# A change to a kernel

A Trainium2 kernel in Tile. Each change is traced through the code before it is run; then its result is given, and at the end why.

## The inputs

From the reference program:

~~~python
D_MODEL = 1024
BATCH = 1
SEQ = 512
DEPTH = 2
GRID_W = 64
CTX_LEN = 256
RWKV_WIDTH = D_MODEL // 2
HEAD_DIM = 64
RWKV_HEADS = RWKV_WIDTH // HEAD_DIM
LORA_W = 64
LORA_A = 64
LORA_G = 128
DECAY_SCALE = 0.606531
GN_EPS = 6.4e-4
RWKV_COLS = 3 * RWKV_WIDTH + 2 * LORA_W + 2 * LORA_A + LORA_G
RWKV_SPLITS = (RWKV_WIDTH, 2 * RWKV_WIDTH, 3 * RWKV_WIDTH, 3 * RWKV_WIDTH + LORA_W, 3 * RWKV_WIDTH + 2 * LORA_W,
               3 * RWKV_WIDTH + 2 * LORA_W + LORA_A, 3 * RWKV_WIDTH + 2 * LORA_W + 2 * LORA_A)
HYENA_WIDTH = D_MODEL // 2
HYENA_COLS = 3 * HYENA_WIDTH
FILTER_BANDS = 16
FILTER_EMB = 1 + 2 * FILTER_BANDS
FILTER_HIDDEN = 64
HYENA_MIN_DECAY = math.log(1e-2) / 1.5
HYENA_MAX_DECAY = math.log(1e-2) / 0.3
GATE_COLS = 2 * D_MODEL
PROJ_COLS = RWKV_COLS + HYENA_COLS + GATE_COLS
N_EXPERTS = 16
N_GROUPS = 4
EXPERTS_PER_GROUP = N_EXPERTS // N_GROUPS
TOP_K = 2
D_EXPERT = D_MODEL
MOE_BLOCK = 128
ALPHA = (2 * DEPTH) ** 0.25
LN_EPS = 1e-5
~~~

The reference program's inputs, by name, type and shape:

~~~text
x: float32 [1, 512, 1024]
c: float32 [1, 1024]
ctx: float32 [1, 256, 1024]
c_ctx: float32 [1024]
w_mod: float32 [2, 1024, 6144]
b_mod: float32 [2, 6144]
w_in: float32 [2, 1024, 5504]
rwkv_mu: float32 [2, 1920]
rwkv_w0: float32 [2, 2, 512]
rwkv_w2: float32 [2, 2, 64, 512]
rwkv_a0: float32 [2, 2, 512]
rwkv_a2: float32 [2, 2, 64, 512]
rwkv_g2: float32 [2, 128, 512]
rwkv_k_k: float32 [2, 512]
rwkv_k_a: float32 [2, 512]
rwkv_r_k: float32 [2, 512]
rwkv_lnx_g: float32 [2, 512]
rwkv_lnx_b: float32 [2, 512]
hy_conv_w: float32 [2, 3, 1536]
hy_conv_b: float32 [2, 1536]
hy_f_w1: float32 [2, 33, 64]
hy_f_b1: float32 [2, 64]
hy_f_w2: float32 [2, 64, 64]
hy_f_b2: float32 [2, 64]
hy_f_w3: float32 [2, 64, 64]
hy_f_b3: float32 [2, 64]
hy_f_wout: float32 [2, 64, 512]
hy_freq: float32 [2, 64]
hy_bias: float32 [2, 512]
w_branch: float32 [2, 2, 512, 1024]
w_out: float32 [2, 1024, 1024]
ln_g: float32 [2, 2, 1024]
ln_b: float32 [2, 2, 1024]
w_router: float32 [1024, 16]
router_bias: float32 [16]
w_gate: float32 [2, 16, 1024, 1024]
w_up: float32 [2, 16, 1024, 1024]
w_down: float32 [2, 16, 1024, 1024]
~~~

## The kernel

This version passes the check below. Parts that the changes do not touch are left out, as marked.

~~~python
import math
from contextlib import ExitStack
import numpy as np
import concourse.bass as bass
from concourse import mybir
F32 = mybir.dt.float32
F32R = mybir.dt.float32r
I32 = mybir.dt.int32
AF = mybir.ActivationFunctionType
ALU = mybir.AluOpType
AX = mybir.AxisListType
PSUM = bass.MemoryType.PSUM
DRAM = bass.MemoryType.DRAM
DS = 0.606531
ALPHA = 4.0 ** 0.25
LN_EPS = 1e-5
GN_EPS = 6.4e-4
NTOK, NCTX, NLAT = 768, 256, 512
CAPS = ([256] + [192] * 4 + [128] * 8 + [64] * 3, [256] + [128] * 8 + [64] * 7)
TURN = ([(0, 15, 14), (1, 13), (2, 5), (3, 6), (4, 7), (8,), (9,), (10,), (11,), (12,)],
        [(0, 15, 14), (1,), (13,), (2,), (12,), (3,), (11,), (4,), (10,), (5,), (6,), (7,), (8,), (9,)])
COMB = (0, 2, 4), (2, 4)
ACT_BUFS = 5
GATES, NPI, NPM = (10, 6), (1, 1), (3, 3)
MODS = (0, 1, 2, 3), ()
RAWB, GSB = (3, 4), (2, 2)
# ... lines 27 to 42 left out
NOVF = (most_overflow(CAPS[0], 2 * NTOK, NTOK), most_overflow(CAPS[1], 2 * NLAT, NLAT))
NSB = tuple(sum(-(-c // 128) for c in caps) for caps in CAPS)
P_BMOD, P_MU, P_W0, P_A0, P_KK, P_KA, P_RK, P_CW, P_CB, P_HB, P_LG, P_LB = 0, 48, 63, 71, 79, 83, 87, 91, 127, 139, 143, 147
NPAR = 151
IO_BLK, IO_THR, IO_TOK, IO_UP, IO_CAP = 256, 320, 328, 336, 464
CON_COLS = (("ident", 128), ("maskR", 384), ("scan", 512), ("cols", 6), ("i16", 256), ("bones", 128), ("sel4", 2))
def perm_channels():
    out = []
    for jp in range(2):
        for hf in range(2):
            for m in range(2):
                h = 2 * (2 * jp + m) + (1 - hf)
                out += list(range(64 * h, 64 * h + 64))
    return np.array(out)
# ... lines 57 to 70 left out
def shape_constants():
    C = {}
# ... lines 73 to 88 left out
    C["sel4"] = np.tile(np.concatenate([np.eye(2), np.eye(2), np.zeros((28, 2))], 0), (4, 1))
# ... lines 90 to 123 left out
class Rwkv:
    def __init__(self, tc, nc, C, pools, emit_ctx=True):
        self.tc, self.nc, self.C = tc, nc, C
        self.pools = pools
        self.emit_ctx = emit_ctx
    RING = 2
    AHEAD = 1
    CD = 0
    def ring(self, pool, i):
        for d in range(2):
            self.PT[d, i] = pool.tile([128, 8, 65], F32, name=f"P{d}{i}", tag=f"P{d}{i}")
            self.TT[d, i] = pool.tile([128, 2, 4, 2, 192], F32, name=f"T{d}{i}", tag=f"T{d}{i}")
    def setup(self):
        pool = self.pools['st']
        for i in range(1, self.RING):
            self.ring(pool, i)
        self.W = pool.tile([128, 16, 32], F32, name="W", tag="W")
        self.Us = [pool.tile([128, 2, 2, 4, 192], F32, name=f"U{i}", tag=f"U{i}") for i in range(self.RING)]
        self.PB, self.SB = [[pool.tile([128, 4, 128], F32, name=f"{n}{d}", tag=f"{n}{d}") for d in range(2)] for n in ("PB", "SB")]
    def fill(self, d, i):
        nc, C = self.nc, self.C
        nc.gpsimd.memset(self.PT[d, i][:, :, 0 if d == 0 else 64], 1.0)
        t = self.TT[d, i]
        idn = lambda h: C['ident'][64*h:64*h+64, None, None, 64*h:64*h+64].to_broadcast([64, 2, 4, 64])
        nc.scalar.copy(t[0:64, :, :, 0, 0:64], idn(0))
        nc.scalar.copy(t[64:128, :, :, 1, 128:192], idn(1))
        if not self.emit_ctx:
            nc.gpsimd.memset(t[64:128, :, :, 0, 64:128], 0.0)
            nc.gpsimd.memset(t[0:64, :, :, 1, 64:128], 0.0)
    def zeros(self):
        ms = self.nc.gpsimd.memset
        for d in range(2):
            for t in (self.PB[d], self.SB[d]):
                ms(t[0:64, :, 64:128], 0.0)
                ms(t[64:128, :, 0:64], 0.0)
        ms(self.W[:, :, 16:32], 0.0)
        if not self.emit_ctx:
            for t in self.Us:
                ms(t[0:64, :, :, :, 64:128].rearrange("p d c j x -> p (d c j) x"), 0.0)
                ms(t[64:128, :, :, :, 0:64].rearrange("p d c j x -> p (d c j) x"), 0.0)
    def front(self, B, d, i):
# ... lines 165 to 170 left out
        rkk = w.tile([128, 3, 4, 128], F32, name="rkk", tag="rkk")
        nc.sync.dma_start(rkk, C['rkk'][pr])
        rT, kT, kkT = rkk[:, 0], rkk[:, 1], rkk[:, 2]
        tw = w.tile([128, 4, 128], F32, name="tw", tag="tw")
        ta = w.tile([128, 4, 128], F32, name="ta", tag="ta")
        for (dst, wt, src, b) in ((tw, C['w2'], C['lw'], C['w0h']), (ta, C['a2'], C['la'], C['a0h'])):
            ps = pl['psl'].tile([128, 4, 128], F32, name="psl", tag="psl")
# ... lines 178 to 188 left out
        P = self.PT[d, i % self.RING]
        o = 1 if d == 0 else 0
        nc.scalar.activation(P[:, :, o:o+64], cum, AF.Exp, scale=-DS/2)
        iP = w.tile([128, 4, 128], F32, name="iP", tag="iP")
# ... lines 193 to 195 left out
        def jct(ap):
            return ap.rearrange("p j (c t) -> p j c t", t=64)
        def od(ap):
            return ap if d == 0 else ap[:, :, :, ::-1]
        TT = self.TT[d, i % self.RING]
        T = [TT[:, c] for c in range(2)]
# ... lines 202 to 211 left out
        kkiP, kiP, g, an = w.tile([128, 4, 128], F32, name="kkiP", tag="kkiP"), iP, w.tile([128, 4, 128], F32, name="g", tag="g"), ta
# ... lines 213 to 223 left out
    def back(self, B, d, i):
        nc, C, pl = self.nc, self.C, self.pools
        emit = self.emit_ctx or B['pr'][d] >= 2
        U, T, K2 = B['U'], B['T'][d], B['K2'][d]
        kE, kO = (slice(0, 64), slice(64, 128)) if i < self.RING else (slice(0, 128), slice(0, 128))
        for c in range(2):
            for jp in range(2):
                pE = pl['psm'].tile([128, 2, 256], F32, name="pE", tag="psm")
                pO = pl['psm'].tile([128, 2, 256], F32, name="pO", tag="psm")
                for jj in range(2):
                    j = 2*jp + jj
                    lE = K2[kE, c, j, 0]; lO = K2[kO, c, j, 1]
                    if emit:
                        nc.tensor.matmul(pE[:, jj, 0:192], lE, T[c][kE, j, 0, :], start=True, stop=True)
                        nc.tensor.matmul(pO[:, jj, 0:192], lO, T[c][kO, j, 1, :], start=True, stop=True)
                    else:
                        v3 = lambda ap: ap.rearrange("p (b t) -> p b t", t=64)[:, ::2, :]
                        nc.tensor.matmul(v3(pE[:, jj, 0:192]), lE, v3(T[c][kE, j, 0, :]), start=True, stop=True)
                        nc.tensor.matmul(v3(pO[:, jj, 0:192]), lO, v3(T[c][kO, j, 1, :]), start=True, stop=True)
                js = slice(2*jp, 2*jp+2)
                M = C['maskR'][:, d]
                b4 = lambda ap: ap.rearrange("p j (b t) -> p j b t", t=64)
                pE4 = pE.rearrange("p j (b t) -> p j b t", t=64); pO4 = pO.rearrange("p j (b t) -> p j b t", t=64)
                Ud = U[:, d, c]
                T4 = T[c].rearrange("p j h (b t) -> p j h b t", t=64)
                nc.scalar.copy(Ud[0:64, js, 0:64], pE[0:64, :, 0:64])
                nc.scalar.copy(T[c][64:128, js, 0, 0:64], pE[64:128, :, 0:64])
                nc.scalar.copy(Ud[64:128, js, 64:128], pO[64:128, :, 128:192])
                nc.scalar.copy(T[c][0:64, js, 1, 128:192], pO[0:64, :, 128:192])
                if emit:
                    me = M[:, 1:3].rearrange("p b t -> p (b t)")[:, None, :]; mo = M[:, 0:2].rearrange("p b t -> p (b t)")[:, None, :]
                    nc.vector.tensor_tensor(Ud[0:64, js, 64:192], pE[0:64, :, 64:192], me[0:64].to_broadcast([64, 2, 128]), ALU.mult)
                    nc.vector.tensor_tensor(T[c][64:128, js, 0, 64:192], pE[64:128, :, 64:192], me[64:128].to_broadcast([64, 2, 128]), ALU.mult)
                    nc.vector.tensor_tensor(T[c][0:64, js, 1, 0:128], pO[0:64, :, 0:128], mo[0:64].to_broadcast([64, 2, 128]), ALU.mult)
                    m1 = M[:, None, 1, :]; m0 = M[:, None, 0, :]
                    nc.vector.tensor_tensor(Ud[64:128, js, 0:64], pO[64:128, :, 64:128], m1[64:128].to_broadcast([64, 2, 64]), ALU.mult)
                    nc.vector.tensor_tensor(Ud[64:128, js, 128:192], pO[64:128, :, 0:64], m0[64:128].to_broadcast([64, 2, 64]), ALU.mult)
                else:
                    m0 = M[:, None, 0, :]
                    lo, hi = slice(0, 64), slice(64, 128)
                    for (dst, src, ps_) in ((Ud[0:64, js, 128:192], pE[0:64, :, 128:192], lo), (T[c][64:128, js, 0, 128:192], pE[64:128, :, 128:192], hi),
                                            (T[c][0:64, js, 1, 0:64], pO[0:64, :, 0:64], lo), (Ud[64:128, js, 128:192], pO[64:128, :, 0:64], hi)):
                        nc.vector.tensor_tensor(dst, src, m0[ps_].to_broadcast([64, 2, 64]), ALU.mult)
    def inverse(self, B):
        nc, C, pl = self.nc, self.C, self.pools
        U = B['U']
# ... lines 270 to 273 left out
        def fv(flat, off, dims):
            return bass.AP(tensor=flat.tensor, offset=flat[:, off:].offset, ap=[list(flat.ap[0])] + [[s, n] for s, n in dims])
        flat = lambda t: t.rearrange("p a b -> p (a b)")
        D = ip.tile([128, 16, 16], F32, name="D", tag="D")
        for i in range(2):
            S = ip.tile([128, 16, 32], F32, name="S", tag="S", bufs=2)
# ... lines 280 to 288 left out
        X = ip.tile([128, 16, 16], F32, name="X", tag="X")
        Df, Xf = flat(D), flat(X)
        tt(Xf, Df, C['i16'], ALU.add)
        tmp = ip.tile([128, 512], F32, name="tmp", tag="tmp")
        Tv = ip.tile([128, 64], F32, name="Tv", tag="Tv")
# ... lines 294 to 313 left out
        XF = ip.tile([128, 16, 32], F32, name="XF", tag="S", bufs=2)
        for a in range(2):
            nc.scalar.activation(XF[:, :, 16 * a:16 * a + 16], X, AF.Copy, scale=cols[:, 4 + a:5 + a])
        Z = ip.tile([128, 16, 32], F32, name="Z", tag="Z")
        nc.vector.transpose(Z.rearrange("p h (a t) -> p t h a", a=2), XF)
        ZT = ip.tile([128, 16, 32], F32, name="ZT", tag="ZT")
        nc.vector.transpose(ZT, Z)
        W = self.W
        psm = pl['psi']
        half = lambda h: slice(64 * h, 64 * h + 64)
        def psi(n, name):
            t = [psm.tile([128, 16, n], F32, name=name, tag=f"psi{h}") for h in range(pl['npi'])]
            return [t[0], t[-1]]
# ... lines 327 to 342 left out
        ZT = ip.tile([128, 16, 32], F32, name="ZT", tag="ZT")
        nc.vector.transpose(ZT, Z)
        WT = ip.tile([128, 16, 32], F32, name="WT", tag="S", bufs=2)
# ... lines 346 to 363 left out
    def new(self, n):
        fp = n
        bp = (1 - n) if n < 2 else 5 - (n - 2)
        return dict(T={}, P={}, K2={}, pr=(fp, bp))
    def load_V(self, d, chunk, R):
        nc, C = self.nc, self.C
        V = C['Vr' if d else 'Vd'][chunk]
        nc.sync.dma_start(R[64:128, :, 0, :], V[64:128])
        nc.sync.dma_start(R[0:64, :, 1, :], V[0:64])
    def start(self):
        nc = self.nc
        self.R = {}
        for d, ch in ((0, 0), (1, 3)):
            R = self.pools['R'].tile([128, 4, 2, 64], F32, name=f"R{d}", tag=f"R{d}")
            nc.vector.memset(R[0:64, :, 0, :], 0.0)
            nc.vector.memset(R[64:128, :, 1, :], 0.0)
            self.load_V(d, ch, R)
            self.R[d] = R
        self.seen = set()
    def order(self, d):
        return list(range(12)) if d == 0 else [3, 2, 1, 0] + list(range(11, 3, -1))
    def chain(self, B, step, n):
        nc, C, pl = self.nc, self.C, self.pools
        for d in range(2):
# ... lines 388 to 392 left out
            R = self.R[d]; T = B['T'][d][c]; U = B['U'][:, d, c]; P = B['P'][d]
# ... lines 394 to 396 left out
            pA = pl['psC'].tile([128, 2, 4, 64], F32, name="pA", tag=f"cA{x}")
            pB = pl['psC'].tile([128, 4, 128], F32, name="pB", tag=f"cB{x}")
# ... lines 399 to 403 left out
            PB, SB = self.PB[d], self.SB[d]
            for h in range(2):
                nc.scalar.copy(PB[hs[h], :, hs[h]], pA[hs[h], 0])
            last = pos == 11
            for j in range(4):
                for h in range(2):
                    for q in range(2):
                        if emit or q == h:
                            mm(pB[hs[q], j, hs[h]], T[:, j, h, ct[h][1 + q]], R[:, j, h],
                               start=(j == 0 and (h == 0 or not emit)), stop=False, skip_group_check=True)
            for j in range(4):
                for h in range(2):
                    mm(pA[hs[h], 1, j], U[:, j, 128:192], PB[:, j, hs[h]], start=True, stop=True)
            for h in range(2):
                nc.scalar.copy(SB[hs[h], :, hs[h]], pA[hs[h], 1])
            for j in range(4):
                if emit:
                    mm(pB[:, j], U[:, j, 0:128], SB[:, j], start=False, stop=(j == 3), skip_group_check=True)
                else:
                    for h in range(2):
                        mm(pB[hs[h], j, hs[h]], U[:, j, hs[h]], SB[:, j, hs[h]], start=False, stop=(j == 3 and h == 1), skip_group_check=True)
            pE, pO = pB[:, :, lo], pB[:, :, hi]
            if not last:
                Rn = pl['R'].tile([128, 4, 2, 64], F32, name=f"R{d}", tag=f"R{d}")
                self.load_V(d, seq[pos+1], Rn)
                li = 64 if d == 0 else 0
                Pv = P.rearrange("p (j c) t -> p j c t", c=2)[:, :, c, li:li+1]
                nc.vector.tensor_tensor(Rn[0:64, :, 0, :], pE[0:64], Pv[0:64].to_broadcast([64, 4, 64]), ALU.mult)
                nc.vector.tensor_tensor(Rn[64:128, :, 1, :], pO[64:128], Pv[64:128].to_broadcast([64, 4, 64]), ALU.mult)
                self.R[d] = Rn
            if emit:
                Y = C['Y'][:, chunk if self.emit_ctx else chunk - 4]
                if chunk in self.seen:
                    nc.vector.tensor_tensor(Y[64:128], pE[64:128], Y[64:128], ALU.add)
                    nc.vector.tensor_tensor(Y[0:64], pO[0:64], Y[0:64], ALU.add)
                else:
                    nc.scalar.copy(Y[64:128], pE[64:128])
                    nc.scalar.copy(Y[0:64], pO[0:64])
                    self.seen.add(chunk)
    def early(self):
        pool, ms = self.pools['hi'], self.nc.gpsimd.memset
        self.PT, self.TT = {}, {}
        self.ring(pool, 0)
        self.K2 = [pool.tile([128, 2, 4, 2, 2, 64], F32, name=f"K2{i}", tag=f"K2{i}") for i in range(2)]
        self.nk2 = 0
        self.B = [self.new(n) for n in range(6)]
        for d in range(2):
            self.fill(d, 0)
            self.front(self.B[0], d, 0)
            t = self.K2[d]
            ms(t[64:128, :, :, 0].rearrange("p c j q x -> p (c j) (q x)"), 0.0)
            ms(t[0:64, :, :, 1].rearrange("p c j q x -> p (c j) (q x)"), 0.0)
    def run(self):
        self.setup()
        B = self.B
        for n in range(6):
            B[n]['U'] = self.Us[n % self.RING]
        self.start()
        for n in range(6):
            for d in range(2):
                if d == 0 and n:
                    self.front(B[n], 1, n)
                elif d == 1 and n < 5:
                    self.front(B[n + 1], 0, n + 1)
                if n == 0 and d == 0:
                    self.zeros()
                if n == 0:
                    for i in range(1, self.RING):
                        self.fill(d, i)
                self.back(B[n], d, n)
                if d == 0 and n:
                    self.chain2(B[n - 1], n - 1)
            self.inverse(B[n])
    def chain2(self, B, n):
        for step in range(2):
            self.chain(B, step, n)
def f32(ap):
    return ap.bitcast(F32)
class Kern:
    def __init__(self, tc, A, dbg=None):
        self.tc, self.nc, self.A = tc, tc.nc, A
        self.dbg = dbg or {}
        self.stop = self.dbg.get("stop")
    def hilo(self, hi, lo, src):
        self.nc.scalar.copy(hi, src)
        self.nc.vector.tensor_tensor(lo, src, f32(hi), ALU.subtract)
    def mm3(self, out, lh, ll, rh, rl, first, last):
        mm = self.nc.tensor.matmul
        mm(out, lh, rh, start=first, stop=False)
        mm(out, lh, rl, start=False, stop=False)
        mm(out, ll, rh, start=False, stop=last)
    def dump(self, name, ap):
        if name in self.A:
            self.nc.sync.dma_start(self.A[name], ap)
    def run(self):
        with ExitStack() as st:
            self.g = st.enter_context(self.tc.tile_pool(name="glob", bufs=1))
            self.dr = st.enter_context(self.tc.tile_pool(name="dr", bufs=1, space=DRAM))
            self.setup()
            for l in range(2):
                self.layer(l)
                if self.stop and self.stop[1] == l:
                    break
    def gt(self, shape, name, dtype=F32):
        return self.g.tile(shape, dtype, name=name, tag=name)
    def dt_(self, shape, name, dtype=F32):
        return self.dr.tile(shape, dtype, name=name, tag=name)
    def setup(self):
        nc, A = self.nc, self.A
        self.C = C = {}
        cc = self.gt([128, 8, 2], "cc")
        nc.sync.dma_start(cc, A["cc"])
        par = self.gt([128, 2, NPAR], "par")
        nc.scalar.dma_start(par, A["par"].rearrange("l p n -> p l n"))
        con = self.gt([128, A["con"].shape[1]], "con")
        nc.scalar.dma_start(con, A["con"])
        o = 0
        for k, n in CON_COLS:
            C[k] = con[:, o:o + n]
            o += n
        C["maskR4"] = C["maskR"].rearrange("p (d b t) -> p d b t", d=2, b=3)
        self.par, self.dpar = [], []
        for l in range(2):
            p = par[:, l]
            d = self.gt([128, 43], f"dpar{l}")
            ts = nc.vector.tensor_scalar
            ts(d[:, 0:15], p[:, P_MU:P_MU + 15], -1.0, 1.0, ALU.mult, ALU.add)
            ts(d[:, 15:31], p[:, P_W0:P_W0 + 16], 0.5, None, ALU.mult)
            ts(d[:, 31:35], p[:, P_KA:P_KA + 4], -0.5, 1.0, ALU.mult, ALU.add)
            ts(d[:, 35:39], p[:, P_KA:P_KA + 4], 0.5, None, ALU.mult)
            ts(d[:, 39:43], p[:, P_KA:P_KA + 4], -1.0, 2.0, ALU.mult, ALU.add)
            self.par.append(p)
            self.dpar.append(d)
        self.c32 = self.gt([128, 8, 32], "c32")
        nc.vector.memset(self.c32, 0.0)
        nc.scalar.activation(self.c32[:, :, 0:2], cc, AF.Silu)
        self.modT = [self.gt([128, 16, 2], f"modT{l}") for l in range(2)]
        self.modrow = [self.dt_([2, 6144], f"modrow{l}") for l in range(2)]
        self.rkk = self.dt_([6, 128, 3, 4, 128], "rkk")
        self.Vd = self.dt_([12, 128, 4, 64], "Vd")
        self.Vr = self.dt_([12, 128, 4, 64], "Vr")
        self.bvd = self.dt_([128, 4, NTOK], "bvd")
# ... lines 546 to 553 left out
    def layer(self, l):
# ... lines 555 to 557 left out
        with ExitStack() as st:
            self.mix_st, self.lora_st = st.enter_context(ExitStack()), st.enter_context(ExitStack())
            self.mix = self.mix_st.enter_context(tc.tile_pool(name="mix", bufs=1, side="right"))
            self.lora = self.lora_st.enter_context(tc.tile_pool(name="lora", bufs=1, side="right"))
            with ExitStack() as s2:
                self.project(l, s2)
            if self.stop == ("B", l):
                return
            with ExitStack() as s2:
                self.rwkv(l, s2)
            if self.stop == ("C", l):
                return
            with ExitStack() as s2:
                self.merge(l, s2, st)
            if self.stop == ("D", l):
                return
            with ExitStack() as s2:
                self.moe(l, s2)
    def zero_overflow(self, pool):
        nc = self.nc
        zero = pool.tile([128, 512], F32, name="zero", tag="zero")
# ... lines 579 to 588 left out
    def mod(self, l, n, wr, sm, acc_, small, kk, dma, tag="mraw"):
        nc, C, A = self.nc, self.C, self.A
        acc = acc_()
        for k0 in range(0, 8, kk):
            raw = wr.tile([128, kk, 512], F32, name="mraw", tag=tag)
# ... lines 594 to 597 left out
        row = sm.tile([128, 512], F32, name="mrow", tag="mrow")
# ... lines 599 to 609 left out
        else:
            nc.tensor.matmul(p[0:2], C["sel4"], row, start=True, stop=True)
            b2 = sm.tile([2, 512], F32, name="mb", tag="mb")
# ... lines 613 to 617 left out
    def project(self, l, st):
# ... lines 619 to 621 left out
        pool = lambda name, bufs, **kw: st.enter_context(tc.tile_pool(name=name, bufs=bufs, **kw))
# ... lines 623 to 626 left out
        xin = s_in.enter_context(tc.tile_pool(name="xin", bufs=2))
        ps = pool("bps", 2, space=PSUM)
        s_pq = ExitStack()
        pq = s_pq.enter_context(tc.tile_pool(name="bpq", bufs=2, space=PSUM))
        if l == 0:
            mr, ms = (s_in.enter_context(tc.tile_pool(name=n, bufs=b)) for n, b in (("mraw", 4), ("msm", 1)))
            for i, n in enumerate((0, 2, 1, 3)):
                self.mod(0, n, mr, ms, lambda: pq.tile([128, 512], F32, name="hz", tag="hz"),
                         lambda: pq.tile([128, 512], F32, name="pq", tag="pq"), 4, (nc.sync, nc.scalar)[i % 2])
        self.lw = self.lora.tile([128, NTOK], F32, name="lw", tag="lw")
        self.la = self.lora.tile([128, NTOK], F32, name="la", tag="la")
        self.w2 = self.lora.tile([128, 512], F32, name="w2", tag="w2")
        self.a2 = self.lora.tile([128, 512], F32, name="a2", tag="a2")
        xh = xp.tile([128, 8, NTOK], F32R, name="xh", tag="xh")
        xl = xp.tile([128, 8, NTOK], F32R, name="xl", tag="xl")
        for s, tbs in ((1, (0, 1)), (0, (2, 3, 4, 5))):
            xb = {}
            for tb in tbs:
                xb[tb] = xin.tile([128, 1024], F32, name="xb", tag="xb", bufs=4)
# ... lines 646 to 648 left out
            for k in range(8):
                p = ps.tile([128, 512], F32, name="pl", tag="pl")
                for i, tb in enumerate(tbs):
                    nc.tensor.transpose(p[:, 128 * i:128 * i + 128], xb[tb][:, 128 * k:128 * k + 128], C["ident"])
                t = xin.tile([128, 512], F32, name="xt", tag="xt")
# ... lines 654 to 662 left out
        sr = s_rkv.enter_context(tc.tile_pool(name="bsr", bufs=2, side="right"))
        s_hp = ExitStack()
        tabs = {}
        def tables():
            hp = s_hp.enter_context(tc.tile_pool(name="hy", bufs=1))
            for g in segl:
                for nm in (("dftl", "idftl"), ("dftc", "idftc"))[g["s"]]:
                    shp = list(A[nm].shape)
                    hi, lo = (hp.tile(shp, F32R, name=nm + q, tag=nm + q) for q in "hl")
                    hs = shp[2] * shp[1] // 2
                    f_ = lambda t: t.rearrange("p k f -> p (k f)")
                    for q in range(2):
                        S = slice(q * hs, q * hs + hs)
                        tr = sg.tile([128, NTOK], F32, name="kk", tag="kk")
# ... lines 677 to 685 left out
        def mod_pools(*bufs):
            mp["p"] = [s_mod.enter_context(tc.tile_pool(name=q, bufs=b)) for q, b in zip(("gmr", "gms"), bufs)]
        def mod():
            self.mod(*next(todo), *mp["p"], lambda: pq.tile([128, 512], F32, name="hz", tag="hz"),
                     lambda: pq.tile([128, 512], F32, name="pq", tag="pq"), 2, nc.sync)
# ... lines 691 to 694 left out
        def step():
            f = next(steps, None)
            if f:
                f()
        def block(b, ctx):
            raw = wr.tile([128, 8, 128], F32, name="raw", tag="raw")
            (nc.sync if b % 2 == 0 else nc.scalar).dma_start(raw, A["w_in"][l, b])
            hi = wh.tile([128, 8, 128], F32R, name="hi", tag="hi")
            lo = wh.tile([128, 8, 128], F32R, name="lo", tag="lo")
            self.hilo(hi, lo, raw)
            pl = ps.tile([128, 512], F32, name="pl", tag="pl")
            px = ps.tile([128, 256], F32, name="px", tag="px") if ctx else None
            L, X = slice(256, 768), slice(0, 256)
# ... lines 708 to 720 left out
        def shift(b, pl, px, dst):
# ... lines 722 to 728 left out
            for p0, p1 in zip(cuts, cuts[1:]):
                P = slice(p0, p1)
# ... lines 731 to 742 left out
        def conv(h, pl, px, dst):
            cw = lambda i: par[:, P_CW + 12 * i + h:P_CW + 12 * i + h + 1]
            cb = par[:, P_CB + h:P_CB + h + 1]
            for p, a, n in ((pl, 256, 512), (px, 0, 256)):
                if p is None:
                    continue
                nc.scalar.activation(dst[:, a:a + n], p, AF.Identity, scale=cw(1), bias=cb)
                stt(dst[:, a + 1:a + n], p[:, 0:n - 1], cw(0), dst[:, a + 1:a + n], ALU.mult, ALU.add)
                stt(dst[:, a:a + n - 1], p[:, 1:n], cw(2), dst[:, a:a + n - 1], ALU.mult, ALU.add)
        T = slice(0 if on else 256, 768)
        segs = ((256, 512), (0, 256)) if on else ((256, 512),)
        full = ((256, 512), (0, 256))
        st_tile = lambda name: sg.tile([128, NTOK], F32, name=name, tag=name)
        for b, dst, fn in ((12, self.lw, AF.Tanh), (13, self.la, None), (14, st_tile("v"), AF.Sigmoid)):
# ... lines 757 to 759 left out
            if fn is not None:
                S = slice(0 if cx else 256, 768)
# ... lines 762 to 764 left out
        for j in range(4):
# ... lines 766 to 774 left out
            for a, n in full:
                p = pq.tile([128, 512], F32, name="pq", tag="pq")
# ... lines 777 to 786 left out
            tf, tb = (sr.tile([128, NTOK], F32, name=q, tag=q) for q in ("tf", "tb"))
            for d, dst in ((0, tf), (1, tb)):
                for a, n in segs:
                    p = pq.tile([128, 512], F32, name="pq", tag="pq")
# ... lines 791 to 797 left out
            rb = sr.tile([128, 128], F32, name="rb", tag="rb")
            nc.vector.tensor_scalar(rb, C["bones"], par[:, P_RK + j:P_RK + j + 1], None, ALU.mult)
            for a, n in segs:
                p = pq.tile([128, 512], F32, name="pq", tag="pq")
# ... lines 802 to 807 left out
            for rev, dd in ((False, self.Vd), (True, self.Vr)):
                vt = sr.tile([128, NTOK], F32, name="vt", tag="vt", bufs=1)
                if rev:
                    vr = sr.tile([128, NTOK], F32, name="vr", tag="vr", bufs=1)
                    nc.scalar.copy(vr, v[:, ::-1])
                for a, n in full:
                    p = pq.tile([128, 512], F32, name="pq", tag="pq")
# ... lines 815 to 829 left out
        hq = s_hy.enter_context(tc.tile_pool(name="hyq", bufs=1))
        for j in range(4):
# ... lines 832 to 837 left out
            for g in segl:
# ... lines 839 to 842 left out
                F = hq.tile([128, 3, 384], F32, name="F", tag="F", bufs=2)
                nc.scalar.dma_start(F[:, :, :hw], self.Fd[l][s][j])
                zf = hq.tile([128, 2, 256], F32, name="zf", tag="zf")
# ... lines 846 to 848 left out
                zh = hq.tile([128, 4, 128], F32R, name="zh", tag="zh")
                zl = hq.tile([128, 4, 128], F32R, name="zl", tag="zl")
                p = pq.tile([128, 4, 128], F32, name="hz", tag="hz")
# ... lines 852 to 855 left out
                Z = []
                for e in range(2):
                    p = pq.tile([128, 512], F32, name="hz", tag="hz")
# ... lines 859 to 862 left out
                Y, t1 = (hq.tile([128, 2, 384], F32, name=q, tag=q, bufs=1) for q in ("Y", "t1"))
# ... lines 864 to 869 left out
                yh = hq.tile([128, 6, 128], F32R, name="yh", tag="yh", bufs=1)
                yl = hq.tile([128, 6, 128], F32R, name="yl", tag="yl", bufs=1)
                for e in range(2):
                    p = pq.tile([128, 4, 128], F32, name="hz", tag="hz")
# ... lines 874 to 876 left out
                p = pq.tile([128, 2, 256], F32, name="hz", tag="hz")
                if s == 0:
# ... lines 879 to 882 left out
                    od = hq.tile([128, 256], F32, name="od", tag="od", bufs=1)
# ... lines 884 to 898 left out
        if GATES[l] < 16:
            self.s_gx = ExitStack()
            gx = self.s_gx.enter_context(tc.tile_pool(name="gx", bufs=1, side="right"))
            self.gx = gx.tile([128, 8, 768 - T.start], F32, name="gx", tag="gx")
# ... lines 903 to 924 left out
    def xsrc(self, l, tb):
        if l == 0:
            return self.A["ctx"][128 * tb:128 * tb + 128] if tb < 2 else self.A["x"][128 * (tb - 2):128 * (tb - 2) + 128]
        return self.xd[tb]
    def rwkv_early(self, l):
        C, tc = self.C, self.tc
        st = self.rw_st = ExitStack()
        pool = lambda name, bufs, **kw: st.enter_context(tc.tile_pool(name=name, bufs=bufs, side="right", **kw))
        pools = dict(hi=pool("rhi", 1), w=pool("rw", 1), psm=pool("rpm", NPM[l], space=PSUM), psl=pool("rpl", 1, space=PSUM))
        dp = self.dpar[l]
        c = dict(rkk=self.rkk, Vd=self.Vd, Vr=self.Vr, lw=self.lw, la=self.la, w2=self.w2, a2=self.a2, w0h=dp[:, 15:23], a0h=dp[:, 23:31],
                 ka0=dp[:, 31:35], ka1=dp[:, 35:39], ident=C["ident"], maskR=C["maskR4"], scan=C["scan"], cols=C["cols"], i16=C["i16"])
        self.rw = Rwkv(tc, self.nc, c, pools, emit_ctx=self.ctx_on)
        self.rw.early()
    def rwkv(self, l, st):
# ... lines 940 to 943 left out
        pool = lambda name, bufs, s=st, **kw: s.enter_context(tc.tile_pool(name=name, bufs=bufs, **kw))
# ... lines 945 to 948 left out
        Y = self.Y = rw.C["Y"] = self.mix.tile([128, 12 - T0 // 64, 4, 64], F32, name="Y", tag="Y")
# ... lines 950 to 954 left out
        for j in range(GATES[l], 16):
            raw = []
            for h in range(2):
                raw.append(gr.tile([128, 4, 128], F32, name="raw", tag="raw", bufs=RAWB[l]))
                nc.sync.dma_start(raw[h], A["w_in"][l, 27 + j][:, 4 * h:4 * h + 4])
            for a, n in segs:
                p = gp.tile([128, 512], F32, name="gp", tag="gp")
                for k in range(8):
                    nc.tensor.matmul(p[:, :n], raw[k // 4][:, k % 4], self.gx[:, k, a - T0:a - T0 + n], start=k == 0, stop=k == 7)
                gs = gr.tile([128, 512], F32, name="gs", tag="gs", bufs=GSB[l])
# ... lines 965 to 975 left out
        self.m = yp.tile([128, 8, NTOK], F32, name="m", tag="m")
        s_gq = ExitStack()
        gq = pool("gq", 1, s_gq, side="right")
        gs, gb = (gq.tile([128, 4, NTOK], F32, name=q, tag=q) for q in ("gs", "gb"))
# ... lines 980 to 983 left out
        g2 = sg.tile([128, 4, 128], F32, name="g2", tag="wb")
# ... lines 985 to 991 left out
        def norm(sl, q):
            y = Y[:, slice(sl.start - T0 // 64, sl.stop - T0 // 64, sl.step)]
            sq = spare[:, 512 * q:512 * q + 512].rearrange("p (n j x) -> p n j x", n=2, j=4)
            mu, va = (sg.tile([128, 2, 4], F32, name=q, tag=q) for q in ("mu", "va"))
# ... lines 996 to 1009 left out
        for b in range(4):
            for a, n in segs:
                p = self.pb.tile([128, 512], F32, name="pb", tag="pb")
                S = slice(a, a + n)
# ... lines 1014 to 1022 left out
        for jp in range(2):
            for cg in range(0 if on else 1, 3):
                p = ps.tile([128, 4, 128], F32, name="pt", tag="pt")
# ... lines 1026 to 1040 left out
    def operand(self, pool, k, name):
        return [pool.tile([128, k, NTOK], F32R, name=name + q, tag=name + q) for q in "hl"]
    def branch(self, l, i, sg):
# ... lines 1044 to 1047 left out
        for db in range(8):
            w = sg.tile([128, 4, 128], F32, name="wb", tag="wb")
            nc.sync.dma_start(w, A["w_branch"][l, db][:, i])
            hi, lo = (sg.tile([128, 4, 128], F32R, name=q, tag=q) for q in ("hi", "lo"))
            self.hilo(hi, lo, w)
            gt = sg.tile([128, NTOK], F32, name="gt", tag="gt")
            nc.sync.dma_start(gt[:, T0:], self.gd[8 * i + db][:, T0:])
            for a, n in ((256, 512), (0, 256)) if self.ctx_on else ((256, 512),):
                S = slice(a, a + n)
                p = self.pb.tile([128, 512], F32, name="pb", tag="pb")
# ... lines 1058 to 1067 left out
    def merge(self, l, st, outer):
        nc, C, A, tc = self.nc, self.C, self.A, self.tc
        on = self.ctx_on
        pool = lambda s, name, bufs, **kw: s.enter_context(tc.tile_pool(name=name, bufs=bufs, **kw))
# ... lines 1072 to 1078 left out
        wr, wh = pool(s_mg, "oraw", 2), pool(s_mg, "ohl", 4)
        with ExitStack() as s2:
            self.branch(l, 0, pool(s2, "dst", 2))
        self.yp_st.close()
        self.mix_st.close()
        self.xp = outer.enter_context(tc.tile_pool(name="xs", bufs=1, side="right"))
        self.xs = self.xp.tile([128, 6, 1024], F32, name="xs", tag="xs")
        if l == 0 and MODS[0]:
            self.mm_st = ExitStack()
            self.mm = [self.mm_st.enter_context(tc.tile_pool(name=q, bufs=b, side="right")) for q, b in (("mmr", 3), ("mms", 1))]
# ... lines 1089 to 1092 left out
        for s in ((0, 1) if on else (0,)):
            for ch in (2, 3, 4):
                rows[s, ch] = rp.tile([128, 1024], F32, name=f"row{s}{ch}", tag=f"row{s}{ch}")
                nc.scalar.dma_start(rows[s, ch], self.mrow(l, s, ch))
        lng, lnb = (rp.tile([128, 1024], F32, name=q, tag=q) for q in ("lng", "lnb"))
        nc.scalar.dma_start(lng, A["ln_g"][l, 0][None, :].to_broadcast([128, 1024]))
        nc.scalar.dma_start(lnb, A["ln_b"][l, 0][None, :].to_broadcast([128, 1024]))
        wrt = rp.tile([128, 8, 16], F32, name="wrt", tag="wrt")
# ... lines 1101 to 1106 left out
        for s in ((0, 1) if on else (0,)):
            t = sg.tile([128, 1024], F32, name="h_", tag="h_")
# ... lines 1109 to 1113 left out
        def load(h, q):
            w = wr.tile([128, 2, 512], F32, name="wo", tag="wo")
            nc.sync.dma_start(w, A["w_out"][l, 256 * q:256 * q + 256, 512 * h:512 * h + 512].rearrange("(k p) f -> p k f", p=128))
            oh = wh.tile([128, 2, 512], F32R, name="oh", tag="oh")
            ol = wh.tile([128, 2, 512], F32R, name="ol", tag="ol")
            self.hilo(oh, ol, w)
            return oh, ol
        def product(p, tb, q, w):
            K = slice(128 * tb, 128 * tb + 128)
            for i in range(2):
                k = 2 * q + i
                self.mm3(p, mh[:, k, K], ml[:, k, K], w[0][:, i], w[1][:, i], k == 0, k == 7)
        def evacuate(p, tb, h):
            H = slice(512 * h, 512 * h + 512)
            t = sg.tile([128, 512], F32, name="t", tag="t")
            tt(t, p, rows[1 if tb < 2 else 0, 2][:, H], ALU.mult)
            stt(self.xs[:, tb, H], self.xs[:, tb, H], ALPHA, t, ALU.mult, ALU.add)
        p = {tb: po.tile([128, 512], F32, name="po", tag="po") for tb in tbs}
# ... lines 1132 to 1138 left out
        for tb in tbs:
            p = po.tile([128, 512], F32, name="po", tag="po")
# ... lines 1141 to 1146 left out
            h_ = sg.tile([128, 1024], F32, name="h_", tag="h_")
# ... lines 1148 to 1150 left out
            hT = sg.tile([128, 8, 128], F32, name="hT", tag="hT")
            for q in range(2):
                p = ps.tile([128, 4, 128], F32, name="ph", tag="ph")
# ... lines 1154 to 1157 left out
            p = ps.tile([128, 16], F32, name="plg", tag="plg")
# ... lines 1159 to 1165 left out
        if l == 0 and MODS[0]:
            for n in MODS[0]:
                self.mod(1, n, *self.mm, lambda: po.tile([128, 512], F32, name="po", tag="po"),
                         lambda: ps.tile([128, 512], F32, name="ph", tag="ph"), 4, nc.sync)
# ... lines 1170 to 1174 left out
    def mrow(self, l, s, ch):
        r = self.modrow[l][s, 1024 * ch:1024 * ch + 1024]
        return r[None, :].to_broadcast([128, 1024])
    def moments(self, sg, src):
        nc = self.nc
        bs = sg.tile([128, 2, 6], F32, name="bs", tag="bs")
        for h in range(2):
            nc.vector.bn_stats(bs[:, h], src[:, 512 * h:512 * h + 512])
        ag = sg.tile([128, 2], F32, name="ag", tag="ag")
        nc.vector.bn_aggr(ag, bs)
        rs = sg.tile([128, 2], F32, name="rs", tag="rs")
        nc.vector.tensor_scalar(rs[:, 0:1], ag[:, 1:2], LN_EPS, None, ALU.add)
        nc.vector.reciprocal(rs[:, 0:1], rs[:, 0:1])
        nc.scalar.activation(rs[:, 0:1], rs[:, 0:1], AF.Sqrt)
        return ag[:, 0:1], rs[:, 0:1]
    def normalise(self, sg, dst, src):
        mu, rs = self.moments(sg, src)
        nm = sg.tile([128, 1], F32, name="nm", tag="nm")
        self.nc.vector.tensor_scalar(nm, mu, rs, -1.0, ALU.mult, ALU.mult)
        self.nc.scalar.activation(dst, src, AF.Identity, bias=nm, scale=rs)
    def filter_steps(self, l, ps):
        return [f for s in range(2 if l == 0 else 1) for f in self.filter_steps1(l, s, ps)]
    def filter_steps1(self, l, s, ps):
# ... lines 1198 to 1205 left out
        pool = lambda st, name, bufs: v[st].enter_context(tc.tile_pool(name=name, bufs=bufs))
        bank = lambda: ps.tile([128, 512], F32, name="hz", tag="hz")
        def start():
            one = pool("st", "f1", 1)
            v["fh"], v["fl"] = (one.tile([128, nb, 512], F32R, name=q, tag=q) for q in ("fh", "fl"))
            v["rn"] = one.tile([128, 4], F32, name="rn", tag="rn")
            v["F"] = pool("st", "fF", 2)
            f2 = v["f2"] = pool("s2", "f2", 1)
            v["h"] = f2.tile([33, n], F32, name="ze", tag="ze")
            nc.sync.dma_start(v["h"], A["zemb"][:, ho:ho + n])
            fw = v["fw"] = f2.tile([64, 3, 64], F32, name="fw", tag="fw")
# ... lines 1217 to 1219 left out
            v["fo"] = f2.tile([64, 512], F32, name="fo", tag="fo")
            nc.sync.dma_start(v["fo"], A["hy_f_wout"][l])
            v["fb"] = f2.tile([64, 4], F32, name="fb", tag="fb")
            nc.sync.dma_start(v["fb"], A["fvec"][l])
            v["ones"] = f2.tile([128, 2], F32, name="ones", tag="ones")
            nc.vector.memset(v["ones"], 1.0)
        def mlp(i):
# ... lines 1227 to 1229 left out
            K = 33 if i == 0 else 64
            h = f2.tile([64, n], F32, name=f"hn{i}", tag="hn", bufs=2)
            q = f2.tile([64, n], F32, name="q", tag="q")
# ... lines 1233 to 1242 left out
        def taps():
            f2 = v["f2"]
            pn = ps.tile([128, 512], F32, name="pq", tag="pq")[:, 0:8 * nb].rearrange("p (c b o) -> p c b o", c=4, o=2)
            for b in range(nb):
                dec = f2.tile([128, 512], F32, name="dec", tag="dec", bufs=2)
# ... lines 1248 to 1258 left out
        def part(q):
# ... lines 1260 to 1262 left out
            tr, th, tl = (v["w"].tile([128, nb, hw], d, name=x, tag=x) for x, d in (("tr", F32), ("th", F32R), ("tl", F32R)))
            nc.scalar.dma_start(tr, A[tab][:, :, q * hw:q * hw + hw])
            self.hilo(th, tl, tr)
            for c in range(4):
                p = bank()[:, :hw]
                K = slice(128 * c, 128 * c + 128)
                for b in range(nb):
                    self.mm3(p, fh[:, b, K], fl[:, b, K], th[:, b], tl[:, b], b == 0, b == nb - 1)
                F = v["F"].tile([128, hw], F32, name="F", tag="F")
# ... lines 1272 to 1284 left out
    def route_setup(self):
        nc, A = self.nc, self.A
        R = self.rt = lambda shape, name, dt=F32: self.xp.tile(shape, dt, name=name, tag=name)
# ... lines 1288 to 1297 left out
    def route(self, t0, t1):
# ... lines 1299 to 1301 left out
        Q = lambda shape, name: self.rt(shape, f"{name}.{t0}")
# ... lines 1303 to 1316 left out
        G = 4 * nb
# ... lines 1318 to 1358 left out
    def moe(self, l, st):
        nc, C, A, tc = self.nc, self.C, self.A, self.tc
        on = self.ctx_on
        pool = lambda s, name, bufs, **kw: s.enter_context(tc.tile_pool(name=name, bufs=bufs, **kw))
# ... lines 1363 to 1368 left out
        NB = nsb + novf
        rt = pool(st, "rt", 1, side="right")
        wr = pool(st, "eraw", 5)
        R = lambda shape, name, dt=F32: rt.tile(shape, dt, name=name, tag=name)
# ... lines 1373 to 1385 left out
        with ExitStack() as s2:
            tp = pool(s2, "rtmp", 1)
            ps = pool(s2, "rps", 1, space=PSUM)
            Q = lambda shape, name: tp.tile(shape, F32, name=name, tag=name)
# ... lines 1390 to 1392 left out
            pt = ps.tile([128, nb, 16], F32, name="pt", tag="pt")
            nc.tensor.matmul(pt.rearrange("p b e -> p (b e)"), self.on1, b2, start=True, stop=True)
            pc = ps.tile([128, nb, 16], F32, name="pc", tag="pc")
# ... lines 1396 to 1463 left out
            pi = ps.tile([128, NB], F32, name="pi", tag="pi")
            for i in range(2):
# ... lines 1466 to 1470 left out
                for b in range(nb):
                    nc.tensor.matmul(pi, o1[:, b], o2[:, b], start=(i + b == 0), stop=(i == 1 and b == nb - 1))
            nc.vector.tensor_copy(idx, pi)
            nc.vector.tensor_copy(nov, sp[:, 31:32])
# ... lines 1475 to 1487 left out
        with ExitStack() as s2:
            P = dict(wh=pool(s2, "ehl", 5), x=pool(s2, "ex", 2), a=pool(s2, "ea", 2), pg=pool(s2, "epg", 2, space=PSUM), wr=wr)
# ... lines 1490 to 1499 left out
            def ahead(g):
                for r in groups[g]:
                    xs[r] = self.gather(P, units[r])
            for g, ranks in enumerate(groups):
# ... lines 1504 to 1507 left out
                for c in range(6):
                    if c == 4 and g + 1 < len(groups):
                        ahead(g + 1)
                    for e in todo:
# ... lines 1512 to 1514 left out
            with tc.For_i(0, n_over, 1) as i:
                ev = nc.sync.value_load(oex[0:1, bass.ds(i, 1)], min_val=0, max_val=15)
                ci = P["x"].tile([128, 1], I32, name="ci", tag="ci")
# ... lines 1518 to 1522 left out
        with ExitStack() as s2:
            sg = pool(s2, "cst", 2, side="right")
            blocks, y = range(b0, 6), {}
            for i in range(2):
                for tb in blocks:
                    y[tb, i] = sg.tile([128, 1024], F32, name=f"y{i}", tag=f"y{i}", bufs=6)
                    nc.gpsimd.indirect_dma_start(out=y[tb, i], out_offset=None, in_=self.yd[0:128 * NB],
                                                 in_offset=bass.IndirectOffsetOnAxis(ap=slot[:, i, tb:tb + 1], axis=0))
            if l == 0 and MODS[1]:
                mps = pool(s2, "mps", 2, space=PSUM)
                for n in MODS[1]:
                    self.mod(1, n, wr, sg, *(lambda q=q: mps.tile([128, 512], F32, name=q, tag=q) for q in ("ma", "mb")), 4, nc.sync, "raw")
            for tb in blocks:
# ... lines 1536 to 1551 left out
                nc.sync.dma_start(self.xd[tb] if l == 0 else A["out"][128 * (tb - 2):128 * (tb - 2) + 128], b)
                if l == 0 and f"d_x2" in A:
                    nc.sync.dma_start(A["d_x2"][:, tb], b)
    def gather(self, P, units):
        nc = self.nc
        xs = []
        for rows, idx, out in units:
            xg = P["x"].tile([128, 1024], F32, name="xg", tag="xg")
            nc.gpsimd.indirect_dma_start(out=xg[0:rows], out_offset=None, in_=self.hd, in_offset=bass.IndirectOffsetOnAxis(ap=idx, axis=0))
            t, part, n = self.transposed(P, rows, lambda k: xg[0:rows, 128 * k:128 * k + 128], "x", len(units) > 1 or rows == 128)
            for q in range(n):
                part(q)
            xs.append(t)
        return xs
    def transposed(self, P, rows, src, name, split):
        n = 4
        if split:
            t = P["x"].tile([128, 8, 2, rows], F32R, name=name, tag=name + str(rows), bufs=2 if rows == 128 else 1)
        else:
            t = P["x"].tile([128, 8, rows], F32, name=name, tag=name + "f", bufs=2)
        def part(q):
            p = P["pg"].tile([128, n, rows], F32, name="pt", tag="pt")
            for i in range(n):
                self.nc.tensor.transpose(p[:, i], src(n * q + i), self.C["ident"][0:rows, 0:rows])
            K = slice(n * q, n * q + n)
            if split:
                self.hilo(t[:, K, 0], t[:, K, 1], p)
            else:
                self.nc.scalar.copy(t[:, K], p)
        return t, part, 8 // n
    def expert(self, l, P, ev, units, xs):
# ... lines 1583 to 1585 left out
        def chunk(c, ops, after):
            acc = [P["pg"].tile([128, 512], F32, name="acc", tag="acc", bufs=6) for u in units]
            for s2 in range(2):
                raw = P["wr"].tile([128, 4, 512], F32, name="raw", tag="raw")
                nc.sync.dma_start(raw, A["w_exp"][l, bass.ds(ev, 1), c, :, 4 * s2:4 * s2 + 4].rearrange("o p k f -> p (o k) f"))
                for s in range(2):
# ... lines 1592 to 1598 left out
                    hi = P["wh"].tile([128, 2, 512], F32R, name="hi", tag="hi")
                    lo = P["wh"].tile([128, 2, 512], F32R, name="lo", tag="lo")
                    self.hilo(hi, lo, src)
                    for (rows, _, _), a, op in zip(units, acc, ops):
                        for i in range(2):
                            f1, e1 = f and i == 0, e and i == 1
                            if rows == 128:
                                self.mm3(a, op[:, k + i, 0], op[:, k + i, 1], hi[:, i], lo[:, i], f1, e1)
# ... lines 1607 to 1616 left out
        def total(rows, a):
            if rows == 128:
                return a
            t = P["a"].tile([64, 512], F32, name="sum", tag="y", bufs=3)
            nc.scalar.copy(t, a[64:128])
            tt(t, a[0:64], t, ALU.add)
            return t
        act = {}
        parts = [self.transposed(P, rows, lambda k, u=u: act[u][:, 128 * (k % 4):128 * (k % 4) + 128], "a", split) for u, (rows, _, _) in enumerate(units)]
        def gate(g):
            for u, (rows, _, _) in enumerate(units):
                act[u] = P["a"].tile([128, 512], F32, name="act", tag="act", bufs=ACT_BUFS)[0:rows]
                nc.scalar.activation(act[u], total(rows, g[u]), AF.Silu)
        def up(h):
            def f(acc):
                for u, (rows, _, _) in enumerate(units):
                    tt(act[u], total(rows, acc[u]), act[u], ALU.mult)
                    parts[u][1](h)
            return f
        def down(h):
            def f(acc):
                for u, (rows, _, out) in enumerate(units):
                    H = slice(512 * h, 512 * h + 512)
                    y = total(rows, acc[u])
                    if rows == 128:
                        y = P["a"].tile([128, 512], F32, name="y", tag="y", bufs=3)
                    if l == 1:
                        tt(y, acc[u] if rows == 128 else y, self.grow[0:rows, H], ALU.mult)
                    elif rows == 128:
                        nc.scalar.copy(y, acc[u])
                    nc.scalar.dma_start(out[:, H], y)
# ... lines 1648 to 1656 left out
    def flush(self):
        f, self.after = self.after, None
        if f:
            f()
_NAMES = ["x", "ctx", "cc", "par", "w_mod", "b_mod", "w_in", "w2", "a2", "g2", "w_branch", "w_out", "ln_g", "ln_b", "w_router", "router_bias",
          "w_exp", "hy_f_w1", "hy_f_w2", "hy_f_w3", "hy_f_wout", "fvec"]
def layout(inputs):
    I = {k: np.asarray(v) for k, v in inputs.items()}
    a = np.ascontiguousarray
    D = {}
# ... lines 1667 to 1696 left out
def kernel(**inputs):
# ... lines 1698 to 1702 left out
    for k, v in {**layout(inputs), **shape_constants()}.items():
        arrays["in_" + k] = v
        A[k] = nc.dram_tensor("in_" + k, v.shape, mybir.dt.from_np(v.dtype), kind="ExternalInput").ap()
    A["out"] = nc.dram_tensor("out_0", (NLAT, 1024), F32, kind="ExternalOutput").ap()
    with tile.TileContext(nc) as tc:
        Kern(tc, A).run()
    r = run_bass_kernel_spmd(nc, [arrays], core_ids=[0])
    return r.results[0]["out_0"].reshape(1, NLAT, 1024)
~~~

## The check

Each version is built for the chip and then run in the instruction-level simulator with its race detector on. The run must end, and the outputs must be finite and agree with the reference within bounds. A version can fail by a data race, a semaphore race, a deadlock, NaN or inf, wrong values, a read of memory that it has not written, or a refusal by the build. The simulator fills memory that was never written with NaN and refuses most reads of bytes that still belong to an earlier tile. Tile gives a tile its slot at its first write; tiles of one tag take their slots in the order in which the code first writes them, while other ready work may be reordered; a deadlock over slots is found when the kernel is built. The race detector takes semaphore waits and drains, with what follows from them, as order. Queue order serves between TensorE's matmuls and transposes, except in the row-tile case below; on another engine it does not order a compute instruction's write after an earlier compute instruction's read, whatever the distance. It also counts as data races, when nothing orders them, two engines on one PSUM bank and 32-partition quadrant, reads included; two matmuls from different row tiles of one tiling mode into one bank and quadrant; and two Pool instructions in which different Q7 cores both read or both write the same 16 partitions, the cores being counted from each operand's start partition. A wait on an engine's compute instruction covers its earlier compute instructions. Most reads of SBUF or PSUM bytes last written under another tensor's name are refused, padding included.

## Change 1, to the kernel above

~~~diff
--- before.py
+++ after.py
@@ -472,7 +472,8 @@
                         self.fill(d, i)
                 self.back(B[n], d, n)
                 if d == 0 and n:
-                    self.chain2(B[n - 1], n - 1)
+                    with self.tc.high_priority(offset=1500):
+                        self.chain2(B[n - 1], n - 1)
             self.inverse(B[n])
     def chain2(self, B, n):
         for step in range(2):
~~~

### Trace

1. The diff has one hunk, in `Rwkv.run`. `self.chain2(B[n - 1], n - 1)` moves, unaltered, under `with self.tc.high_priority(offset=1500):`. No operand, shape, tag, pool or engine is altered. What changes is the scheduling rank of the instructions in `chain`: DMAs into `R{d}`, matmuls into `cA{x}` and `cB{x}`, copies to `PB`/`SB`, and writes of `Rn` and `Y`. The context manager emits no instruction in the printed text.

2. Which trips does it cover? The guard is `d == 0 and n`, so n = 1..5 raise chains 0..4. For n = 0 nothing happens. No call for `B[5]` is printed in `run`; `rwkv` is partly left out. Each raised chain is two steps over both directions, and every instruction of it gets the same shift, so relative rank inside a chain stays as written.

3. Can a raised chain read its inputs too early? Chain 0, traced at n = 1, reads `B['U'][:, d, c]` = `Us[0]`, `B['T'][d][c]` from ring 0, `P`, and whatever `inverse(B[0])` produces. Those writers are traced earlier, so the read-after-write edges exist before the scheduler ranks anything. Rank chooses among ready instructions only. At n = 3, chain 2 reads ring slot 0, last filled by `front(B[2], ...)` and `back(B[2], ...)`; the same edges hold. At n = 5, chain 4 is likewise after unit 4.

4. Can a later overwrite slip in front of it? With `RING = 2`, `front(B[n + 1], 0, n + 1)` writes `PT[0, (n+1) % 2]` and `TT[0, (n+1) % 2]`, the slot that chain n-1 reads. For n = 1 that is slot 0 on both sides. The call is traced at d = 1, after the chain at d = 0, so it is a write after a recorded read and needs the chain finished. `Us[0]` is next written by `back(B[2])` at n = 2, again after. Raising the chain favours this order.

5. Do the slots of tag `R{d}` close a cycle? `load_V(d, seq[pos+1], Rn)` depends only on `Vd`/`Vr` in DRAM and a slot, so could the hoisted DMA take a slot before the tile from `start` does? First writes of one tag follow code order, and `start` memsets its `R` before any chain. The next `Rn` can be loaded ahead, but its predecessors already hold slots and need only earlier work. `cA{x}` and `cB{x}` are named nowhere else in the printed text. The tag `psm` and the tiles of `w` serve `front` and `back`, not the chain. Each slot that a printed chain instruction needs waits only for earlier work, so no cycle appears.

6. Could the accumulation in `pB` be disturbed? `start=(j == 0 and (h == 0 or not emit))` comes before the other matmuls of its quadrants, with the `SB` products last. The Trainium skill's PSUM page says that a `first_mm` clears bits over the whole bank in the written quadrants, so a late start would lose sums. Could h = 1 be ready first, since its half of `Rn` is written separately? The bank tracker keeps two TensorE writes to one bank in queue order, and a uniform shift keeps their rank too. The Trainium skill's PSUM page says that matmuls complete in program order.

7. Row tiles and banks: the chain's printed matmuls contract all 128 partitions (`U[:, ...]`, `R[:, ...]`), hence one row tile. `back` with i < 2 uses rows 0-63 for `pE` and 64-127 for `pO`, each [128, 2, 256] fp32 = 2048 bytes, a bank each. New interleaving between chain and `back` matmuls touches different live tiles, hence different banks. ScalarE and VectorE reads of `pB`, for `Rn` and `Y`, get same-bank serialisation within that tensor.

8. `PB`, `SB` and `Y` are persistent. Raised chain 0 overwrites the diagonal blocks after `zeros`, and the off-diagonal zeros read by `SB[:, j]` were written by `zeros` under the same names at n = 0. `Y` additions follow the Python set `seen`, fixed at trace time, and their edges follow that order.

9. Space and operands are unaltered. The riskiest access is the early `load_V` into `Rn`, closed by first-write order on its tag. The remaining doubt is the builder's handling of the priority context, on which no printed line shows a fault. The forecast is that the version passes.

Verdict before the run: it passes the check (chance of passing: 90 in 100).

### Result

The version passed the check.

## Why change 1 passed

A near version produced NaN or inf:

~~~text
NonfiniteError: pB_21026 has 59 nan elements, 0.360107421875%
~~~

From that version to this one:

~~~diff
--- before.py
+++ after.py
@@ -472,6 +472,7 @@
                         self.fill(d, i)
                 self.back(B[n], d, n)
-                if d == 1 and n:
-                    self.chain2(B[n - 1], n - 1)
+                if d == 0 and n:
+                    with self.tc.high_priority(offset=1500):
+                        self.chain2(B[n - 1], n - 1)
             self.inverse(B[n])
     def chain2(self, B, n):
~~~

The place at risk is the two-slot ring. Chain n-1 reads `T = B['T'][d][c]` and `P = B['P'][d]` from slot (n-1) % 2. On trip n, for n < 5, the `d == 1` pass calls `self.front(B[n + 1], 0, n + 1)`, whose `self.TT[d, i % self.RING]` and `self.PT[d, i % self.RING]` pick slot (n+1) % 2, the same one. `if d == 0 and n:` traces the chain before that call, so Tile orders the rewrite after the chain's reads. `high_priority` only ranks ready work and removes no recorded dependency.

The near version's `if d == 1 and n:` traced the chain after that front. Chain 0 at n = 1 then read what `front` of unit 2 had written into direction-0 `T` and `P`, against `U` of unit 0. Its message names `pB`: 59 NaN at 0.3601 % means 16384 elements, a quarter of the [128, 4, 128] tile and the size of one 64 × 4 × 64 read such as `pE[0:64]`. `pB` is summed from `T`, `U`, `R` and `SB`. Likely the mismatched operands grew until an inf turned to NaN; the message does not give that arithmetic, and `front` is partly left out. The `d == 0` form without the priority was the passing kernel.

The deciding rule comes from the code: trace order decides which write a read sees, and a ring of 2 allows no front of unit n+1 before chain n-1.

On a chip. No chip run of this version is shown, and a pass in the simulator leaves that open.

The trace in hindsight. The forecast was right. Step 4 decided it: `front(B[n + 1], 0, n + 1)` reuses the slot that chain n-1 reads and is traced after it; 2 % 2 and 0 % 2 are both slot 0 for n = 1. Step 5 on slots and step 9 on the priority context left the builder's ranking open, and parts of `front`, `inverse` and `chain` were left out; the pass settles those doubts for this build and simulator run.

To carry over. When a consumer call is moved or re-prioritised in a loop over a ring of buffers, compute the slot of each producer call traced before it and check that none rewrites the slot the consumer still needs; a priority alone leaves recorded dependencies standing.
